# A change to a kernel

A Trainium2 kernel in Tile. Each change is traced through the code before it is run; then its result is given, and at the end why.

## The inputs

From the reference program:

~~~python
D_MODEL = 1024
BATCH = 1
SEQ = 512
DEPTH = 1
DEC_BATCH = 1
DEC_SEQ = 64
PAST_LEN = 1024
CHUNK = 64
D_MIX = D_MODEL
N_HEADS = 8
HEAD_DIM = 64
ATTN_DIM = N_HEADS * HEAD_DIM
IDX_HEADS = 8
IDX_DIM = 64
TOPK_MAX = 256
CONV_DIM = D_MIX - ATTN_DIM
CONV_WIDTH = 31
D_FF = 4 * D_MODEL
Q_BLOCK = CHUNK
EPS = 1e-6
NEG_INF = -1e30
PROJ_SIZES = (ATTN_DIM, ATTN_DIM, ATTN_DIM, IDX_HEADS * IDX_DIM, IDX_DIM, IDX_HEADS, CONV_DIM, CONV_DIM)
PROJ_DIM = int(sum(PROJ_SIZES))
PROJ_SPLITS = tuple(int(v) for v in np.cumsum(PROJ_SIZES)[:-1])
kernel_name = "hybrid_dsa_conformer_stream_step"
_drawn_inputs = setup_inputs
def setup_inputs(seed: int = 0) -> dict:
    key = jax.random.key(seed)
    ks = jax.random.split(key, 24)
    nrm = lambda k, shape, scale: jax.random.normal(k, shape, jnp.float32) * scale
    return {
        "x_prompt": nrm(ks[0], (BATCH, SEQ, D_MODEL), 1.0),
        "x_sample": nrm(ks[1], (DEC_BATCH, DEC_SEQ, D_MODEL), 1.0),
        "c_prompt": nrm(ks[2], (BATCH, D_MODEL), 1.0),
        "c_sample": nrm(ks[3], (DEC_BATCH, D_MODEL), 1.0),
        "cache_k": nrm(ks[4], (DEPTH, DEC_BATCH, PAST_LEN, N_HEADS, HEAD_DIM), 1.0),
        "cache_v": nrm(ks[5], (DEPTH, DEC_BATCH, PAST_LEN, N_HEADS, HEAD_DIM), 1.0),
        "cache_kidx": nrm(ks[6], (DEPTH, DEC_BATCH, PAST_LEN, IDX_DIM), 1.0),
        "state_conv": nrm(ks[7], (DEPTH, DEC_BATCH, CONV_WIDTH - 1, CONV_DIM), 0.5),
        "w_ada": nrm(ks[8], (DEPTH, D_MODEL, 6 * D_MODEL), 0.5 * D_MODEL ** -0.5),
        "b_ada": nrm(ks[9], (DEPTH, 6 * D_MODEL), 0.02),
        "norm1_g": 1.0 + nrm(ks[10], (DEPTH, D_MODEL), 0.02),
        "w_in": nrm(ks[11], (DEPTH, D_MODEL, PROJ_DIM), D_MODEL ** -0.5),
        "conv_w": nrm(ks[12], (DEPTH, CONV_WIDTH, CONV_DIM), CONV_WIDTH ** -0.5),
        "conv_b": nrm(ks[13], (DEPTH, CONV_DIM), 0.02),
        "conv_ln_g": 1.0 + nrm(ks[14], (DEPTH, CONV_DIM), 0.02),
        "conv_ln_b": nrm(ks[15], (DEPTH, CONV_DIM), 0.02),
        "w_out": nrm(ks[16], (DEPTH, D_MIX, D_MODEL), D_MIX ** -0.5),
        "norm2_g": 1.0 + nrm(ks[17], (DEPTH, D_MODEL), 0.02),
        "w_ff1": nrm(ks[18], (DEPTH, D_MODEL, D_FF), D_MODEL ** -0.5),
        "w_ff2": nrm(ks[19], (DEPTH, D_FF, D_MODEL), D_FF ** -0.5),
        "final_g": 1.0 + nrm(ks[20], (D_MODEL,), 0.02),
    }
def setup_inputs(seed=0):
    import zlib
    import numpy as np
    out = dict(_drawn_inputs(seed))
    spreads = {}
    factors = {'cache_k': 3.119,
     'norm1_g': 2.803,
     'conv_b': 8.0,
     'conv_ln_g': 26.945,
     'conv_ln_b': 25.196,
     'norm2_g': 6.245,
     'final_g': 8.379}
    for name, (base, spread) in spreads.items():
        noise = np.random.default_rng([zlib.crc32(name.encode()), seed]).standard_normal(out[name].shape)
        drawn = base * np.exp(spread * noise) if base else spread * noise
        out[name] = __import__('jax').numpy.asarray(drawn.astype(out[name].dtype))
    for name, factor in factors.items():
        out[name] = (out[name] * factor).astype(out[name].dtype)
    return out
~~~

## The kernel

This version passes the check below. Parts that the changes do not touch are left out, as marked.

~~~python
from contextlib import ExitStack
import concourse.bass as bass
import concourse.tile as tile
from concourse import mybir
from concourse._compat import with_exitstack
FT = mybir.dt.float32
FR = mybir.dt.float32r
BF = mybir.dt.bfloat16
I32 = mybir.dt.int32
AF = mybir.ActivationFunctionType
OP = mybir.AluOpType
AX = mybir.AxisListType
D = 1024
NK = 8
SEQ, SAMP = 512, 64
TOK = SEQ + SAMP
HALF = TOK // 2
JS = (slice(0, HALF), slice(HALF, TOK))
LS = (slice(0, 320), slice(320, TOK))
LT = ((0, 128), (128, 128), (256, 64), (320, 128), (448, 128))
SEGS = (((0, HALF, 0),), ((0, SEQ - HALF, 0), (SEQ - HALF, HALF, 1)))
PAST = 1024
KEYS = PAST + SAMP
KH = KEYS // 2
# ... lines 25 to 27 left out
FF = 4096
NP_ = 4
KP = FF // 128 // NP_
# ... lines 31 to 35 left out
UW = HALO + SEQ + HALO + SAMP
CW = UW - HALO
# ... lines 38 to 45 left out
C_Q, C_K, C_V, C_QI, C_KI, C_GA, C_GB = 0, 512, 1024, 1536, 2048, 2120, 2632
WI_SCALE = 0.3535533845424652 * 0.125
SH1, SC1, G1, SH2, SC2, G2 = range(6)
R_B, R_G1, R_G2, R_CB, R_LG, R_LB, R_N = 0, 48, 56, 64, 68, 72, 76
A, B, S = slice(0, 64), slice(64, 128), slice(SEQ, TOK)
def f(ap):
    return ap.bitcast(FT)
def pump(g, n):
    for _ in range(n):
# ... lines 55 to 59 left out
def step_kernel(ctx: ExitStack, tc: tile.TileContext, io):
    nc = tc.nc
    act, dve, pool, pe = nc.scalar, nc.vector, nc.gpsimd, nc.tensor
    def new_pool(stack, name, bufs=1):
        return stack.enter_context(tc.tile_pool(name=name, bufs=bufs, reuse_waits="tile"))
# ... lines 65 to 69 left out
    ps = ctx.enter_context(tc.tile_pool(name="ps", bufs=1, space=bass.MemoryType.PSUM))
    def mt(shape, dt, name, tag="m", bufs=2):
        return med.tile(shape, dt, name=name, tag=tag, bufs=bufs)
    def bank(tag, bufs):
        return ps.tile([128, 512], FT, name="ps_" + tag, tag=tag, bufs=bufs)
# ... lines 75 to 78 left out
    def p_tp():
        return bank("tp", 2)
    def p_av():
        return bank("av", 1)
    def copy_to(eng, out, in_, scale=None):
        if eng is act:
            act.activation(out, in_, AF.Copy, scale=1.0 if scale is None else scale)
        elif eng is pool:
            pool.tensor_scalar(out, in_, 1.0, 1.0, op0=OP.mult, op1=OP.mult)
        elif scale is None:
            eng.tensor_copy(out, in_)
        else:
            eng.tensor_scalar(out, in_, scale, None, op0=OP.mult)
    def sub(eng, out, a, b):
        eng.tensor_tensor(out, a, b, op=OP.subtract)
    x_p, x_s = io["x_prompt"][0], io["x_sample"][0]
    w_ada, w_in, w_out = io["w_ada"][0], io["w_in"][0], io["w_out"][0]
    w_ff1, w_ff2 = io["w_ff1"][0], io["w_ff2"][0]
# ... lines 97 to 102 left out
    for s, ap in enumerate((io["c_prompt"], io["c_sample"])):
# ... lines 104 to 107 left out
    for i in range(5):
        src, n = xtile(i)
        t = stp.tile([128, D], FT, name=f"xtok{i}")
        nc.sync.dma_start(t[:n], src)
        xt.append((t, n))
        for r, ap in parts[2 * i:2 * i + 2]:
            k = ap.shape[1] // 128
            nc.sync.dma_start(rows[r:r + k, :], ap.rearrange("o (n c) -> (o n) c", c=128))
    BLOCKS = ((0, 2), (2, 2), (4, 2), (6, 1), (7, 1))
    def load_block(b):
        f0, nf = BLOCKS[b]
        tiles = []
        for v in range(2):
            for kh in range(2):
                t = stp.tile([128, 4, 256], FT, name="ada", tag="ada", bufs=ADA)[:, :, :128 * nf]
                c0 = 1024 * v + 128 * f0
                nc.sync.dma_start(t, w_ada[512 * kh:512 * kh + 512, c0:c0 + 128 * nf].rearrange("(k p) c -> p k c", p=128))
                tiles.append(t)
        return tiles
    wraw = {}
    def load_w(name, src, r0, c0, n=128):
        raw = wgt.tile([128, NK, 128], FT, name="wraw", tag="wraw", bufs=3)
        nc.sync.dma_start(raw[:, :, :n], src[r0:r0 + 1024, c0:c0 + n].rearrange("(k p) c -> p k c", p=128))
        wraw[name] = (raw, n)
    def split_w(name, hi=None, lo=None, eng=pool):
        raw, n = wraw.pop(name)
        if hi is None:
            hi = wgt.tile([128, NK, 128], FR, name="whi", tag="whi", bufs=2)
            lo = wgt.tile([128, NK, 128], FR, name="wlo", tag="wlo", bufs=2)
        copy_to(act, hi[:, :, :n], raw[:, :, :n])
        sub(eng, lo[:, :, :n], raw[:, :, :n], f(hi[:, :, :n]))
# ... lines 139 to 150 left out
    ada.append(load_block(1))
    load_w("ga0", w_in, 0, C_GA)
    for b in (2, 3, 4):
        ada.append(load_block(b))
# ... lines 155 to 164 left out
    pa = mt([128, 128], FT, "pa")
# ... lines 166 to 172 left out
    cs = cst.tile([128, NK, 32], FT, name="cs")
    pool.memset(cs, 0.0)
    cols = cst.tile([128, 128], FT, name="cols")
    def columns():
        t = p_tp()
# ... lines 178 to 180 left out
        t = p_tp()
# ... lines 182 to 187 left out
    def mod_steps(g, f0, nf, operand):
        w = 128 * nf
        t = p_tp()
# ... lines 191 to 196 left out
        m = mt([128, 512], FT, "modrow", "mr", 1)
        copy_to(act, m[:, :w], t[:, :w])
        yield P["MODL"]
        t = p_tp()
        for c in range(nf):
            pe.matmul(t[:, 4 * c:4 * c + 4], lhsT=m[:, 128 * c:128 * c + 128], rhs=sel, start=True, stop=True)
        r = slice(f0, f0 + nf)
        src = t[:, :4 * nf].rearrange("p (c v s) -> p v s c", v=2, s=2)
        def both(c0):
            return cols[:, None, c0:c0 + nf].to_broadcast([128, 2, nf])
        for v in range(2):
            dve.tensor_tensor(mod[:, 2 * g + v, :, r], src[:, v], both(R_B + 16 * g + 8 * v + f0), op=OP.add)
# ... lines 209 to 212 left out
    hat = stp.tile([128, NK, TOK], FT, name="hat")
    def rms(i):
        t, n = xt[i]
        junk = mt([128, D], BF, "junk")
        r = ssq[:n, i:i + 1]
        act.activation(junk[:n], t[:n], AF.Square, accum_out=r)
# ... lines 219 to 228 left out
            copy_to(act if b else dve, hat[:, 4 * b:4 * b + 4, 128 * i:128 * i + n],
                    p[:, :4 * n].rearrange("p (k c) -> p k c", k=4))
    hT = []
    def modulate(k):
        h = big.tile([128, 2, TOK], FR, name="h", tag="b")
        full = mt([128, TOK], FT, "hfull")
        for s, r in ((0, slice(0, SEQ)), (1, S)):
            a, b = mod[:, SC1, s, k:k + 1], mod[:, SH1, s, k:k + 1]
            act.activation(h[:, 0, r], hat[:, k, r], AF.Identity, scale=a, bias=b)
            dve.tensor_scalar(full[:, r], hat[:, k, r], a, b, op0=OP.mult, op1=OP.add)
        sub(dve, h[:, 1, :], full, f(h[:, 0, :]))
        hT.append(h)
    def mm3(out, w, src, cs_, first, last):
        hi, lo = w
        pe.matmul(out, lhsT=hi, rhs=src[:, 0, cs_], start=first, stop=False)
        pe.matmul(out, lhsT=hi, rhs=src[:, 1, cs_], start=False, stop=False)
        pe.matmul(out, lhsT=lo, rhs=src[:, 0, cs_], start=False, stop=last)
    behind = [None]
    raws, ready, side, flags = [], [], [], set()
    def w_cols(c0):
        return w_in[:, c0:c0 + 128].rearrange("(k p) c -> p k c", p=128)
    def w_rows(hf, mm):
        return w_out[512 * hf:512 * hf + 512, 256 * mm:256 * mm + 256].rearrange("(k p) c -> p k c", p=128)
    def f_rows(src, r0, c0):
        return src[r0:r0 + 1024, c0:c0 + 128].rearrange("(k p) c -> p k c", p=128)
    order = [w_cols(C_QI + 128 * p) for p in range(4)]
    for c in (1, 2, 3):
        order += [w_cols(C_GB + 128 * c), w_cols(C_GA + 128 * c)]
    for p in range(4):
        order += [w_cols(c0 + 128 * p) for c0 in (C_V, C_K, C_Q)]
# ... lines 259 to 271 stand in the diff
        if raws:
            raw = raws.pop(0)
            hi, lo = stay.pop(0)() if len(stay) > len(raws) + len(order) else [
                wgt.tile([128, 1024], FR, name=nm, tag=nm, bufs=2) for nm in ("whi", "wlo")]
            for c in (slice(0, 512), slice(512, 1024)):
                copy_to(act, hi[:, c], raw[:, c])
                behind[0] = (second[0] if c.start else pool).tensor_tensor(lo[:, c], raw[:, c], f(hi[:, c]), op=OP.subtract).ins
            ready.append((hi, lo))
    def take():
        fetch()
        w = ready.pop(0)
        split()
        return w
    def spawn(g, wait=1):
        side.append([wait, g])
    def tick():
        for e in list(side):
            e[0] -= 1
            if e[0] <= 0:
                try:
                    e[0] = next(e[1]) or 1
                except StopIteration:
                    side.remove(e)
    def until(cond):
        while not cond():
            tick()
    def mtile(evac):
        hi, lo = take()
        for j in range(2):
            t = p_acc()
            for k in range(NK):
                c = slice(128 * k, 128 * k + 128)
                mm3(t[:, :HALF], (hi[:, c], lo[:, c]), hT[k], JS[j], k == 0, k == NK - 1)
                tick()
            evac(j, t[:, :HALF], JS[j])
    def evac_stack(dst, scale):
        def go(j, p, cs_):
            copy_to(act, dst[A, 0, cs_], p[A], scale)
            copy_to(act, dst[B, 1, cs_], p[B], scale)
            for o, s, hi in ((dst[B, 0, cs_], A, dst[A, 0, cs_]), (dst[A, 1, cs_], B, dst[B, 1, cs_])):
                if scale is None:
                    sub(dve, o, p[s], f(hi))
# ... lines 314 to 316 left out
    kiw = mt([128, TOK], FT, "kiw")
    kip = big.tile([128, 2, TOK], FR, name="kip", tag="b")
    def evac_ki(j, p, cs_):
# ... lines 320 to 322 left out
        sub(dve, kip[A, 1, cs_], p[A], f(kip[A, 0, cs_]))
        sub(dve, kip[B, 1, cs_], p[A], f(kip[A, 0, cs_]))
    banks = []
    fw = {}
    def first_w(m, eng):
        hl = [stp.tile([128, NK, 128], FR, name=f"fw{m}{z}") for z in range(2)]
# ... lines 329 to 338 left out
    def products(k, *ms):
        h = hT[k]
        for i in ((0, 1), (2,)):
            for m in ms:
                hi, lo, n = fw[m]
                for j in range(2):
                    t = banks[2 * m + j][:n, :HALF]
                    for z in i:
                        w, x = ((hi, 0), (lo, 0), (hi, 1))[z]
                        pe.matmul(t, lhsT=w[:, k, :n], rhs=h[:, x, JS[j]], start=k + z == 0, stop=k == NK - 1 and z == 2)
# ... lines 349 to 352 left out
    def conv_setup():
        t = p_tp()
# ... lines 355 to 358 left out
        for b in range(16):
            for s in range(4):
                pe.matmul(t[32 * s:32 * s + 32, 8 * b:8 * b + 8], lhsT=small[:, 0, 32 * b:32 * b + 32],
                          rhs=ident[:, 32 * s:32 * s + 8], start=True, stop=True, tile_position=(0, 32 * s), skip_group_check=True)
# ... lines 363 to 379 left out
    def step(*todo):
        if not banks:
            banks.extend([p_acc(), p_acc(), p_acc(), p_lg(), p_lg(), p_av()])
        for e in todo:
            if isinstance(e, int):
# ... lines 385 to 399 left out
    fetch()
    fetch()
# ... lines 402 to 405 left out
    split()
    step((5, 1), (5, 2), (6, 0), (7, 0))
    for j in range(2):
        evac_ki(j, banks[j][:, :HALF], JS[j])
# ... lines 410 to 414 left out
    drm = mid.enter_context(tc.tile_pool(name="drm", bufs=1, space=bass.MemoryType.DRAM))
    def dt_(shape, dt, name):
        return mdp.tile(shape, dt, name=name, tag="d", bufs=7)
    def conv_pe(c):
# ... lines 419 to 421 left out
        ud = drm.tile([128, UW + 4], FT, name="ud", tag="ud", bufs=2)
# ... lines 423 to 425 left out
        for h in range(3):
            rps.append(dt_([128, 4, RW], FT, "rep"))
# ... lines 428 to 430 left out
        for h in range(3):
            t = p_av()
            for g in range(8):
                for cg in range(4):
                    pe.matmul(t[32 * cg:32 * cg + 32, :CT], lhsT=wd[:, 8 * cg + g, :], rhs=rps[h][:, cg, 4 * g:4 * g + CT],
                              start=g == 0, stop=g == 7, tile_position=(0, 32 * cg), skip_group_check=True)
# ... lines 437 to 442 left out
    def glu_evac(c):
        u[c] = mdp.tile([128, UW + 4], FT, name="u", tag="u", bufs=4)
# ... lines 445 to 448 left out
        sig = mt([128, TOK], FT, "sig", "m", 2)
        def evac_gb(j, p, cs_):
            act.activation(sig[:, cs_], p, AF.Sigmoid)
        def evac_ga(j, p, cs_):
            for a, b, s in SEGS[j]:
                o = HALO + HALF * j + a + HALO * s
                dve.tensor_tensor(u[c][:, o:o + b - a], p[:, a:b], sig[:, HALF * j + a:HALF * j + b], op=OP.mult)
        return evac_gb, evac_ga
    def conv_state(c):
        t = p_tp()
        for s, o in enumerate((SEQ, SEQ + HALO + SAMP)):
            pe.transpose(t[:HALO, 128 * s:128 * s + 128], u[c][:, o:o + HALO], ident)
        m = mt([128, 2, 128], FT, "cso")
        copy_to(act, m[:HALO], t[:HALO, :256].rearrange("p (s x) -> p s x", s=2))
        for s, nm in enumerate(("conv_prompt", "conv_sample")):
# ... lines 464 to 471 left out
    def conv_taps(c):
        for j in range(W):
            src, w = u[c][:, j:j + CW], cw[:, c, j:j + 1]
            if j == 0:
                dve.tensor_scalar(yc[c], src, w, cols[:, R_CB + c:R_CB + c + 1], op0=OP.mult, op1=OP.add)
            else:
                dve.scalar_tensor_tensor(yc[c], src, w, yc[c], op0=OP.mult, op1=OP.add)
            yield
    ev = glu_evac(0)
    for e, o in zip(ev, (2, 4)):
        for j in range(2):
            e(j, banks[o + j][:, :HALF], JS[j])
    qi = [big.tile([128, 2, TOK], FR, name="qi", tag="b") for _ in range(4)]
    diag = mdp.tile([128, 12, 128], FR, name="diag")
# ... lines 486 to 488 left out
    kic = [dt_([128, 1024], FR, "kic") for _ in range(2)]
    score = [None] + [mdp.tile([128, 512], FT, name="score", tag="pT", bufs=4)[:, :NKEY[i]] for i in (1, 2, 3)]
    dm = [mdp.tile([128, NKEY[i]], FR, name=f"dm{i}") for i in range(4)]
    def keys():
        t = p_tp()
# ... lines 494 to 505 left out
        for b in range(2):
            t = p_tp()
            for c in range(4):
                pe.transpose(t[:, 128 * c:128 * c + 128], ckr[:, 4 * b + c].rearrange("p a d -> p (a d)"), ident)
            r = slice(512 * b, 512 * b + 512)
            copy_to(act, kic[0][:, r], t)
            sub(dve, kic[1][:, r], t, f(kic[0][:, r]))
# ... lines 513 to 518 left out
    def scores():
        qis = dt_([128, 4, 2, SAMP], FR, "qis")
        sacc = dt_([128, KEYS], FT, "sacc")
        sful.append(big.tile([128, KH], FT, name="sful", tag="b"))
        def prompt(h):
            for i in (1, 2, 3):
# ... lines 525 to 529 left out
                r = mt([128, 512], FT, "relu")
                act.activation(r[:, :n], t[:, :n], AF.Relu)
# ... lines 532 to 538 left out
        def sample(p):
            r = dt_([128, KEYS], FT, "srelu")
            lhs = qis[:, p].rearrange("p s t -> p (s t)")
            for c, (a, b) in enumerate(CH):
                t = p_lg() if c < 2 else p_tp()
# ... lines 544 to 546 left out
                act.activation(r[:, a:b], t[:, :b - a], AF.Relu)
# ... lines 548 to 552 left out
        def total():
            for a, b, bank_ in ((0, 512, p_lg), (512, KH, p_tp)):
                t = bank_()
                for s in range(2):
                    pe.matmul(t[64 * s:64 * s + 64, :b - a], lhsT=par[:, :64], rhs=sacc[:, KH * s + a:KH * s + b], start=True,
                              stop=True, tile_position=(0, 64 * s), skip_group_check=True)
# ... lines 559 to 561 left out
        for p in range(4):
            while qdone[0] < p + 1:
# ... lines 564 to 574 left out
    def distance(i):
        n = NKEY[i]
        d = mdp.tile([128, 512], FT, name="dist", tag="pr", bufs=2)[:, :n]
# ... lines 578 to 582 left out
    def topk_prompt():
        def steps(*ts):
            m8 = [sml.tile([128, 8], FT, name="m8", tag="m8") for _ in ts]
# ... lines 586 to 589 left out
        def penalty(i):
            n = NKEY[i]
            pen = mt([128, 512], FT, "pen")
# ... lines 593 to 606 left out
    low = [29, 27, 25, 24] + list(range(22, -1, -2))
    dms = []
    def topk_sample(sful):
# ... lines 610 to 614 left out
        dms.append(big.tile([128, KEYS], FR, name="dms", tag="b"))
        gc = mdp.tile([128, 2, KH], BF, name="gc", tag="sp", bufs=1)
        eq, cum = gc[:, 0], gc[:, 1].bitcast(mybir.dt.int16)
        def swap(dst, src):
            for o, i in ((A, B), (B, A)):
                dve.tensor_scalar(dst[o], src[i], -1.0, None, op0=OP.mult)
        def count(thr, op):
# ... lines 622 to 730 left out
    def attn_prompt(p):
        while p not in st or ("qkv", p) not in flags or ("dm", 1) not in flags:
# ... lines 733 to 758 left out
        def values(i):
            av = p_av()
            pts = [probT.pop(2 * i + s) for s in range(2)]
            for c in range(i + 1):
                for s in range(2):
                    pe.matmul(av[64 * s:64 * s + 64, :128], lhsT=vt[:, c, 64 * s:64 * s + 64],
                              rhs=pts[s][:, 128 * c:128 * c + 128], start=c == 0, stop=c == i, tile_position=(0, 64 * s),
                              skip_group_check=True)
# ... lines 767 to 780 left out
    def attn_sample(p):
        def load(nm, c):
            t = mdp.tile([128, 4, 128], FT, name="ct", tag="ct", bufs=2)
            src = io[nm][0, 0].rearrange("(i p) h d -> p i (h d)", p=128)
# ... lines 785 to 793 left out
        def kturn(c):
# ... lines 795 to 797 left out
            kk[c] = mdp.tile([128, 2, 512], FR, name="kT", tag="kT", bufs=1)
            copy_to(act, kk[c][:, 0], t)
            sub(dve, kk[c][:, 1], t, f(kk[c][:, 0]))
        def logits(c):
# ... lines 802 to 804 left out
            k = kk.pop(c)
            for x, (ql, kl) in enumerate(((0, 0), (0, 1), (1, 0))):
# ... lines 807 to 824 left out
        for b, (a, e) in enumerate(CH):
            t = p_tp()
# ... lines 827 to 830 left out
            pT = mdp.tile([128, 512], FT, name="sprobT", tag="pT", bufs=4)
            copy_to(act if b else dve, pT[:n, :128 * w], t[:n, :128 * w])
            pTs.append((pT, n, w))
            yield P["TT"]
        av = p_av()
        for b, (pT, n, w) in enumerate(pTs):
            for c in range(w):
                for s in range(2):
                    lhs = cv[b][:, c, 64 * s:64 * s + 64] if b < 2 else vsn[:, 128 * p + 64 * s:128 * p + 64 * s + 64]
                    pe.matmul(av[64 * s:64 * s + 64, :64], lhsT=lhs, rhs=pT[:n, 128 * c + 64 * s:128 * c + 64 * s + 64],
                              start=b + c == 0, stop=b == 2, tile_position=(0, 64 * s), skip_group_check=True)
        copy_to(act, mixT[p][:, 0, S], av[:, :64])
        sub(dve, mixT[p][:, 1, S], av[:, :64], f(mixT[p][:, 0, S]))
        flags.add(("sample", p))
        yield
    def mod_rest():
        def load(g, fb):
            tl = []
            for v in range(2):
                t = mdp.tile([128, NK, 128], FT, name="ada2", tag="ada2", bufs=2)
                c0 = 2048 * g + 1024 * v + 128 * fb
                nc.sync.dma_start(t, w_ada[:, c0:c0 + 128].rearrange("(k p) c -> p k c", p=128))
                tl.append(t)
            return tl
        todo = [(g, fb) for g in (1, 2) for fb in range(8)]
        nxt = load(*todo[0])
        yield P["MOD"]
        for i, (g, fb) in enumerate(todo):
            yield from mod_steps(g, fb, 1, lambda v, kh, kk: nxt[v][:, 4 * kh + kk, :])
            if i + 1 < len(todo):
                nxt = load(*todo[i + 1])
            yield P["MOD"]
        flags.add("mod")
    def spread(acc, scale, dst, dg):
        t = p_tp()
# ... lines 866 to 869 left out
        r = sml.tile([128, 8], FT, name="rs", tag="rs", bufs=2)[:, :5]
# ... lines 871 to 875 left out
        ta, tb = p_tp(), p_tp()
        pe.matmul(ta, lhsT=ones, rhs=dg[:, :SEQ], start=True, stop=True)
        pe.matmul(tb[:, :SAMP], lhsT=ones, rhs=dg[:, SEQ:TOK], start=True, stop=True)
# ... lines 879 to 882 left out
    def conv_norm():
        while "taps" not in flags:
            yield
        sm = mdp.tile([128, UW + 4], FT, name="csum", tag="u", bufs=4)
# ... lines 887 to 890 left out
        YR = ((0, SEQ, 0), (SEQ, TOK, SEQ + HALO))
# ... lines 892 to 894 left out
        s2 = mdp.tile([128, UW + 4], FT, name="csq", tag="u", bufs=4)
        for c in range(4):
            for (a, b, o), t in zip(YR, mean):
                sub(dve, yc[c][:, a:b], yc[c][:, o:o + b - a], t[:, :b - a])
            sq = sm if c else s2
            act.activation(sq[:, :TOK], yc[c][:, :TOK], AF.Square)
            if c:
                pool.tensor_tensor(s2[:, :TOK], s2[:, :TOK], sm[:, :TOK], op=OP.add)
        yield P["CN2"]
        yield from spread(s2[:, :TOK], 1.0 / 512.0, sm[:, :TOK], s2[:, :640])
        for c in range(4):
            y = yc[c][:, :TOK]
            dve.tensor_tensor(y, y, sm[:, :TOK], op=OP.mult)
            act.activation(y, y, AF.Silu, bias=cols[:, R_LB + c:R_LB + c + 1], scale=cols[:, R_LG + c:R_LG + c + 1])
        flags.add("norm")
    def mix_conv():
        for c in range(4):
            m = big.tile([128, 2, TOK], FR, name="mixc", tag="b")
            copy_to(act, m[:, 0], yc[c][:, :TOK])
            sub(dve, m[:, 1], yc[c][:, :TOK], f(m[:, 0]))
            mixC.append(m)
    x1 = []
    def residual_in():
        for _ in range(4):
            x1.append(big.tile([128, 2, TOK], FT, name="x1", tag="b"))
        todo = [(b, i) for b in range(2) for i in range(5)]
        xs = []
        def load():
            if todo:
                b, i = todo.pop(0)
                src, n = xtile(i)
                t = dt_([128, 512], FT, "xre")
                nc.sync.dma_start(t[:n], src[:, 512 * b:512 * b + 512])
                xs.append((t, n))
        load()
        load()
        for b in range(2):
            for i in range(5):
                t, n = xs.pop(0)
                q = p_tp()
# ... lines 935 to 942 left out
    def residual(t, r, m, g):
        xm = x1[m // 2][:, m % 2]
        for s, a, b in ((0, r.start, min(r.stop, SEQ)), (1, max(r.start, SEQ), r.stop)):
            if a < b:
                dve.scalar_tensor_tensor(xm[:, a:b], t[:, a - r.start:b - r.start], mod[:, g, s, m:m + 1], xm[:, a:b],
                                         op0=OP.mult, op1=OP.add)
    def out_half(src, done):
        late = []
        for mm in range(4):
            hi, lo = take()
            for m in (2 * mm, 2 * mm + 1):
                for j in range(2):
                    t = p_acc()
                    for k in range(4):
                        c = slice(256 * k + 128 * (m % 2), 256 * k + 128 * (m % 2) + 128)
                        mm3(t[:, :HALF], (hi[:, c], lo[:, c]), src[k], JS[j], k == 0, k == 3)
                        tick()
                    late.append((t, JS[j], m, G1))
                    if ("x1", m // 4) not in flags and len(late) == 3:
                        until(lambda: ("x1", m // 4) in flags)
                    if ("x1", m // 4) in flags:
                        while late:
                            residual(*late.pop(0))
                    done(m, j)
    def prepare():
        for i, b in enumerate(low):
# ... lines 969 to 978 left out
        for p in range(4):
            for s in range(2):
                r = slice(64 * s, 64 * s + 64)
# ... lines 982 to 986 left out
    def convs_pe():
        for c in PEC:
            while "scores" not in flags or ("glu", c) not in flags:
# ... lines 990 to 992 left out
    def convs():
        taps = [conv_taps(c) for c in range(4)]
        yield P["S0"]
        for _ in range(P["T0"]):
            next(taps[0])
            yield P["TPE"]
        while "prompt" not in flags:
            yield
        for c in VEC:
            for _ in range(W - P["T0"] if c == 0 else W):
# ... lines 1003 to 1033 left out
    ffp = new_pool(late, "ff")
    def ft_(shape, dt, name):
        return ffp.tile(shape, dt, name=name, tag="d", bufs=23)
# ... lines 1037 to 1040 left out
    s2 = ft_([128, TOK], FT, "s2x")
    h2 = [ft_([128, 2, TOK + 2], FR, "h2") for _ in range(NK)]
    for m, h in enumerate(h2):
        copy_to(act, h[:, 0, TOK:], mod[:, SH2, :, m])
    for m, h in enumerate(h2):
        sub(dve, h[:, 1, TOK:], mod[:, SH2, :, m], f(h[:, 0, TOK:]))
    owed = []
    def settle():
        while owed:
            owed.pop(0)()
    def norm2(m, j):
        xm, h, r = x1[m // 2][:, m % 2], h2[m], JS[j]
        settle()
        q = p_tp()[:, :HALF]
        segs = [(slice(HALF * j + o, HALF * j + e), mod[:, SC2, s, m:m + 1]) for o, e, s in SEGS[j]]
        for c, a in segs:
            act.activation(h[:, 0, c], xm[:, c], AF.Copy, scale=a)
        act.activation(q, xm[:, r], AF.Square)
        def rest():
            for c, a in segs:
                dve.scalar_tensor_tensor(h[:, 1, c], xm[:, c], a, f(h[:, 0, c]), op0=OP.mult, op1=OP.subtract)
            if m == 0:
                copy_to(dve, s2[:, r], q)
            else:
                dve.tensor_tensor(s2[:, r], q, s2[:, r], op=OP.add)
        owed.append(rest)
    out_half(mixT, norm2)
    settle()
    rbc = ft_([128, TOK], FT, "rbc")
    dg = ft_([128, 640], FT, "dg2")
    turns = [0]
    def p_ff():
        turns[0] += 1
        return (p_av, p_lg, p_lg, p_acc, p_acc, p_acc)[turns[0] % 6]()
    def weight():
        return [w.rearrange("p (k c) -> p k c", k=NK) for w in take()]
    def group(t, w, src, r, ks):
        for k in ks:
            mm3(t, (w[0][:, k], w[1][:, k]), src[k], r, k == 0, k == NK - 1)
    FRONT, LAST = range(NK - 1), range(NK - 1, NK)
    JX = (slice(0, HALF), slice(HALF, TOK + 2))
    def ff1(ts, parts=(range(NK),)):
        w = weight()
        for ks in parts:
            for j in (1, 0):
                if j not in ts:
                    ts[j] = p_ff()[:, :HALF + 2 * j]
                group(ts[j], w, h2, JX[j], ks)
            yield
    def ff1_evac(ts):
        a = ft_([128, 2, TOK], FR, "a")
        z = mt([128, TOK], FT, "z")
        bs = sml.tile([128, 2], FT, name="bs", tag="bs")
        copy_to(dve, bs, ts[1][:, HALF:HALF + 2])
        def half(j):
            r, q = JS[j], ts[j][:, :HALF]
            dve.tensor_tensor(z[:, r], q, rbc[:, r], op=OP.mult)
            settle()
            for o, e, s in SEGS[j]:
                y = z[:, HALF * j + o:HALF * j + e]
                act.activation(y, y, AF.Relu, bias=bs[:, s:s + 1])
            act.activation(q, z[:, r], AF.Square)
            def rest():
                copy_to(dve, a[:, 0, r], q)
                sub(dve, a[:, 1, r], q, f(a[:, 0, r]))
            owed.append(rest)
# ... lines 1107 to 1110 left out
    OPS = ("11", "12", "22", "s1", "s2", "s3", "s4")
    ops = {}
    def normalize(i):
        full[i] = ft_([128, 2, TOK], FT, "full")
        for z in range(2):
            m, y = i + 4 * z, full[i][:, z]
            dve.tensor_tensor(y, x1[m // 2][:, m % 2], rbc, op=OP.mult)
            for r, s in ((slice(0, SEQ), 0), (S, 1)):
                act.activation(y[:, r], y[:, r], AF.Identity, scale=mod[:, SC2, s, m:m + 1], bias=mod[:, SH2, s, m:m + 1])
    def operands():
        for n, o in enumerate(OPS):
            ops[o] = [big.tile([128, 2, TOK], FR, name="op", tag="b") if 2 * n + e < 9 else ft_([128, 2, TOK], FR, "op")
                      for e in range(2)]
        for i in range(4):
            a11, a21 = full[i][:, 0, JS[0]], full[i][:, 0, JS[1]]
            a12, a22 = full[i][:, 1, JS[0]], full[i][:, 1, JS[1]]
            t = ft_([128, 4, HALF], FT, "sums")
            c = slice(HALF * (i % 2), HALF * (i % 2) + HALF)
            def put(o, src):
                x = ops[o][i // 2]
                copy_to(act, x[:, 0, c], src)
                sub(dve, x[:, 1, c], src, f(x[:, 0, c]))
            dve.tensor_tensor(t[:, 0], a21, a22, op=OP.add)
            sub(dve, a21, a11, a21)
            sub(dve, t[:, 1], t[:, 0], a11)
            sub(dve, t[:, 2], a12, t[:, 1])
            yield
            put("11", a11)
            put("12", a12)
            yield
            put("22", a22)
            put("s3", a21)
            yield
            put("s1", t[:, 0])
# ... lines 1145 to 1258 stand in the diff
        fetch()
        fetch(spare)
        w = ready.pop(0)
        if m == NK - 2:
            split()
        return [v.rearrange("p (k c) -> p k c", k=NK) for v in w]
    def first_layer():
        t0, t1 = {}, {}
        g = ff1(t0, (FRONT, LAST))
        scales = spread(s2, 1.0 / D, rbc, dg)
        next(g)
        pump(scales, 1)
        pump(g, 2)
        pump(ff1(t1), 2)
        pump(scales, 2)
        a_ = [ff1_evac(t0)]
        t2 = {}
        pump(ff1(t2), 2)
        a_ += [ff1_evac(t1), ff1_evac(t2)]
        while len(a_) < KP:
            t = {}
            pump(ff1(t), 2)
            a_.append(ff1_evac(t))
            if len(a_) in (4, 5, 6, 7):
                normalize(len(a_) - 4)
        settle()
        return a_
    def second_layer(ws, ms, a_, rs):
        gs = [(m, r, p_ff()[:, :r.stop - r.start]) for m in ms for r in rs]
        for m, r, t in gs:
            group(t, ws[m], a_, r, FRONT)
# ... lines 1290 to 1298 stand in the diff
                second_layer(ws, (m,), a_, JS[::-1])
                pump(prep, 2)
            else:
                for r in JS:
                    t = p_ff()[:, :HALF]
# ... lines 1304 to 1317 stand in the diff
    nc.sync.dma_start(fg, bass.AP(tensor=g.tensor, offset=g.offset, ap=[[0, 128], [1, D]]))
    fs = cst.tile([128, 5, 8], FT, name="fs")
    def final(i, o, n, ks, y, p):
        t = p()
        w = 128 * len(ks)
        for c, k in enumerate(ks):
            pe.transpose(t[:n, 128 * c:128 * c + 128], x1[k // 2][:, k % 2, o:o + n], ident)
        r = slice(128 * ks[0], 128 * ks[0] + w)
        dve.tensor_tensor(y[:n, r], t[:n, :w], fg[:n, r], op=OP.mult)
        junk = mt([128, 512], FT, "junk2")
        act.activation(junk[:n, :w], t[:n, :w], AF.Square, accum_out=fs[:n, i, ks[0] // 2:ks[0] // 2 + 1])
    def finish(i0, i1, ys):
        n = LT[i0][1]
        v = fs[:n, i0:i1]
        dve.tensor_reduce(v[:, :, 4:5], v[:, :, :4], axis=AX.X, op=OP.add)
        act.activation(v[:, :, 5:6], v[:, :, 4:5], AF.Sqrt, bias=eps[:n], scale=1.0 / D)
        dve.reciprocal(v[:, :, 6:7], v[:, :, 5:6])
        for i, y in zip(range(i0, i1), ys):
            o = LT[i][0]
            dve.tensor_scalar(y[:n, :512], y[:n, :512], fs[:n, i, 6:7], None, op0=OP.mult)
            act.activation(y[:n, 512:], y[:n, 512:], AF.Copy, scale=fs[:n, i, 6:7])
            for c in (slice(0, 512), slice(512, D)):
                if o < SEQ:
                    nc.sync.dma_start(io["y_prompt"][0, o:min(o + n, SEQ), c], y[:min(n, SEQ - o), c])
                if o + n > SEQ:
                    nc.sync.dma_start(io["y_sample"][0, :, c], y[SEQ - o:n, c])
    pool.memset(fs, 0.0)
    ws = [weight(), weight()]
    second_layer(ws, (0, 1), a_, LS[:1])
    for m in range(2, NK):
        ws.append(weight())
        t = p_ff()[:, :320]
        group(t, ws[m], a_, LS[0], range(NK))
        residual(t, LS[0], m, G2)
    ys = [ft_([128, D], FT, "y") for _ in range(2)]
    for m in range(NK):
        t = p_ff()[:, :TOK - 320]
        group(t, ws[m], a_, LS[1], range(NK))
        residual(t, LS[1], m, G2)
        if m < 3:
            o, n = LT[m]
            y = ft_([128, D], FT, "y")
            final(m, o, n, (0, 1, 2, 3), y, p_lg)
            final(m, o, n, (4, 5, 6, 7), y, p_tp)
            finish(m, m + 1, (y,))
        for ks in ((0, 1, 2, 3), (4, 5, 6), (7,)):
            if ks[-1] == m:
                for i, p in ((3, p_lg), (4, p_tp)):
# ... lines 1366 to 1368 left out
_INS = ["x_prompt", "x_sample", "c_prompt", "c_sample", "cache_k", "cache_v", "cache_kidx", "state_conv", "w_ada",
        "b_ada", "norm1_g", "w_in", "conv_w", "conv_b", "conv_ln_g", "conv_ln_b", "w_out", "norm2_g", "w_ff1",
        "w_ff2", "final_g"]
# ... lines 1372 to 1375 left out
def kernel(**inputs):
# ... lines 1377 to 1381 left out
    for name in _INS:
# ... lines 1383 to 1386 left out
        io[name] = nc.dram_tensor(name, a.shape, mybir.dt.from_np(a.dtype), kind="ExternalInput").ap()
    for name, shape in _OUTS:
        io[name] = nc.dram_tensor(name, shape, FT, kind="ExternalOutput").ap()
# ... lines 1390 to 1392 left out
    return tuple(r.results[0][name] for name, _ in _OUTS)
~~~

## The check

Each version is built for the chip and then run in the instruction-level simulator with its race detector on. The run must end, and the outputs must be finite and agree with the reference within bounds. A version can fail by a data race, a semaphore race, a deadlock, NaN or inf, wrong values, a read of memory that it has not written, or a refusal by the build. The simulator fills memory that was never written with NaN and refuses most reads of bytes that still belong to an earlier tile. Tile gives a tile its slot at its first write; tiles of one tag take their slots in the order in which the code first writes them, while other ready work may be reordered; a deadlock over slots is found when the kernel is built.

## Change 1, to the kernel above

~~~diff
--- before.py
+++ after.py
@@ -259,13 +259,22 @@
     order += [w_rows(hf, mm) for hf in (1, 0) for mm in range(4)]
     for part in range(NP_):
         order += [f_rows(w_ff1, 0, 128 * (KP * part + m)) for m in range(KP)]
-        order += [f_rows(w_ff2, 128 * KP * part, 128 * m) for m in range(NK)]
+        if part in (0, NP_ - 1):
+            order += [f_rows(w_ff2, 128 * KP * part, 128 * m) for m in range(NK)]
+        else:
+            for m in range(NK):
+                v = w_ff2[128 * KP * part:128 * KP * part + 1024, 128 * m:128 * m + 128].rearrange("(k e p) c -> p e k c", p=128, e=2)
+                order.append([v[:, 0], v[:, 1]])
     stay = []
     def fetch(home=None):
         if order:
             raw = home() if home else wgt.tile([128, 1024], FT, name="wraw", tag="wraw", bufs=3)
             src = order.pop(0)
-            nc.sync.dma_start(raw.rearrange("p (k c) -> p k c", k=src.shape[1]), src)
+            if not isinstance(src, list):
+                src = [src]
+            w = 1024 // len(src)
+            for e, v in enumerate(src):
+                nc.sync.dma_start(raw[:, w * e:w * e + w].rearrange("p (k c) -> p k c", k=v.shape[1]), v)
             raws.append(raw)
     second = [pool]
     def split():
@@ -1145,114 +1154,191 @@
             put("s2", t[:, 1])
             put("s4", t[:, 2])
             yield
+    def spare():
+        return ft_([128, 1024], FT, "wraw2")
     pairs, blocks = {}, {}
+    KINDS = [("in", 1), ("out", 1), ("in", 2), ("out", 2), ("in", 3)]
+    PAIRS = KP // 2
+    line = []
+    for n, (kind, part) in enumerate(KINDS):
+        o = PAIRS * n
+        if kind == "out":
+            line += [(o, 0), (o + 1, 0), (o, 2), (o, 1), (o, 4), (o, 3), (o + 1, 2), (o, 5), (o, 6),
+                     (o + 1, 1), (o + 1, 4), (o + 1, 3), (o + 2, 0), (o + 1, 5), (o + 1, 6)]
+            line += [(o + 2, b) for b in range(1, 7)] + [(o + 3, b) for b in range(7)]
+        else:
+            line += [(o + q, b) for q in range(PAIRS) for b in range(7)]
+    END = len(line)
+    due, count = {}, [0]
+    def at(g, rank, fn, *args):
+        count[0] += 1
+        due.setdefault(g, []).append((rank, count[0], fn, args))
+    def perform(g):
+        while due.get(g):
+            due[g].sort(key=lambda e: e[:2])
+            _, _, fn, args = due[g].pop(0)
+            fn(*args)
     def bring(q):
-        b0, b1 = raws.pop(0), raws.pop(0)
-        x = p_tp()
-        copy_to(act, x, b1[:, :512])
-        pairs[q] = [b0[:, :512], b0[:, 512:], b1[:, :512], b1[:, 512:], x]
-    def sums(q, n):
-        if n == 2:
-            pairs[q].append(p_tp())
-        b11, b21, b12, b22, x, *y = pairs[q]
-        out, u, v = ((b12, b22, x), (x, x, b11), (y and y[0], b22, x), (y and y[0], b21, y and y[0]))[n]
-        sub(dve, out, u, v)
+        if q not in pairs:
+            pairs[q] = [raws.pop(0), raws.pop(0), None, None]
+        return pairs[q]
+    def half_of(q, n):
+        b0, b1 = bring(q)[:2]
+        return (b0[:, :512], b0[:, 512:], b1[:, :512], b1[:, 512:])[n]
+    def sum1(q):
+        bring(q)[2] = ft_([128, 512], FT, "wsum")
+        sub(pool, pairs[q][2], half_of(q, 2), half_of(q, 0))
+    def sum2(q):
+        x = pairs[q][3] = p_tp()
+        copy_to(act, x, half_of(q, 3))
+        sub(dve, x, x, pairs[q][2])
+    def sum3(q):
+        b12 = half_of(q, 2)
+        sub(pool, b12, half_of(q, 3), b12)
+    def sum4(q):
+        x = pairs[q][3]
+        sub(dve, x, half_of(q, 1), x)
     def block(g):
-        q, b = g // 7, g % 7
-        b11, b21, b12, b22, x, y = pairs[q] if len(pairs[q]) == 6 else pairs[q] + [None]
-        src = (b11, y, b21, b12, x, y, b22)[b]
+        q, b = line[g]
+        src = pairs[q][3 if b in (1, 5) else 2] if b in (1, 4, 5) else half_of(q, {0: 0, 2: 1, 3: 2, 6: 3}[b])
         nm = ("whi", "wlo")[g % 2]
         w = blocks[g] = wgt.tile([128, 1024], FR, name=nm, tag=nm, bufs=2).rearrange("p (z c) -> p z c", z=2)
         copy_to(act, w[:, 0], src)
-        return lambda: sub(dve if b in (1, 4, 5) else pool, w[:, 1], src, f(w[:, 0]))
+        return lambda: sub(dve if b in (1, 5) else pool, w[:, 1], src, f(w[:, 0]))
+    def block_at(g, h):
+        late_ = []
+        at(g, 1, lambda: late_.append(block(h)))
+        at(g, 9, lambda: late_.pop()())
+    for h, (q, b) in enumerate(line):
+        g = h - 3 if h != 2 else 0
+        block_at(g, h)
+        if b == 1:
+            at(h - 6, 0, sum1, q)
+            at(h - 4, 8, sum2, q)
+        if b == 3:
+            at(h - 5, 0, sum3, q)
+        if b == 5:
+            at(h - 6, 8, sum4, q)
+    for q in range(len(KINDS) * PAIRS):
+        at(7 * q + 1, 9, fetch)
+        if q < len(KINDS) * PAIRS - 2:
+            at(7 * q + 1, 9, fetch, spare)
+    def last_split():
+        second[0] = dve
+        split()
+        second[0] = pool
+    at(END - 2, 9, last_split)
     MOVING = ("11", "s2", "12", "s3", "s1", "22", "s4")
+    opa = {}
     def early(n):
-        if n == 0:
-            bring(0)
-            sums(0, 0)
-            sums(0, 1)
-        else:
-            sums(0, 2)
-            for g in range(2):
-                block(g)()
-    def made(q, a, r):
-        act.activation(q, q, AF.Relu)
-        act.activation(q, q, AF.Square)
-        copy_to(act, a[:, 0, r], q)
-        owed.append(lambda: sub(dve, a[:, 1, r], q, f(a[:, 0, r])))
-    def fast_layer():
-        a_ = []
-        end = 7 * (KP // 2)
-        bk = old = None
-        for g in range(end + 2):
-            q, s = g // 7, g % 7
-            if s == 0:
-                old, bk = bk, {}
-            if g < end:
-                if s in (0, 1, 4):
-                    bk[s] = p_ff()[:, :HALF]
-                t = bk[(0, 1, 0, 1, 4, 1, 4)[s]]
-                w, x = blocks.pop(g), ops[MOVING[s]]
-                for k in range(4):
-                    c = slice(128 * k, 128 * k + 128)
-                    r = slice(HALF * (k % 2), HALF * (k % 2) + HALF)
-                    for n, (z, y) in enumerate(((0, 0), (0, 1), (1, 0))):
-                        pe.matmul(t, lhsT=w[:, z, c], rhs=x[k // 2][:, y, r], start=s in (0, 1, 4) and k + n == 0,
-                                  stop=k == 3 and n == 2, skip_group_check=True)
-            if s == 1 and g < end:
-                bk["y"] = mt([128, 2, HALF], FT, "y3")
-                copy_to(act, bk["y"][:, 0], bk[0])
-            todo = [block(h) for h in ((2, 3) if g == 0 else (g + 3,)) if h < end]
-            if s == 0 and old:
-                dve.tensor_tensor(old[4], old[4], old["u"], op=OP.add)
-                settle()
-                made(old[1], a_[-2], JS[1])
-            if s == 1 and old:
-                settle()
-                made(old[4], a_[-1], JS[0])
-            if g >= end:
-                continue
-            if s == 1:
-                sums(q, 3)
-            if s == 2:
-                bk["u"] = mt([128, 2, HALF], FT, "u2")[:, 0]
-                dve.tensor_tensor(bk["u"], bk[1], bk["y"][:, 0], op=OP.add)
-            if s == 3:
+        for g in ((-5,), (-3, -2), (-1,))[n]:
+            perform(g)
+    def small_(name):
+        return ffp.tile([128, HALF], FT, name=name, tag="va", bufs=2)
+    def into(o, i):
+        if i % 2 == 0:
+            opa[o, i // 2] = ft_([128, 2, TOK], FR, "opa")
+        c = slice(HALF * (i % 2), HALF * (i % 2) + HALF)
+        x = opa[o, i // 2]
+        return x[:, 0, c], x[:, 1, c]
+    def fast(first, a_=None):
+        kind, part = KINDS[first // PAIRS]
+        bk = [{} for _ in range(PAIRS)]
+        g0 = 7 * first
+        for g in range(g0, g0 + 7 * PAIRS):
+            Q, b = line[g]
+            i = Q - first
+            k_ = bk[i]
+            if b in (0, 1, 4):
+                k_[b] = p_ff()[:, :HALF]
+            t = k_[(0, 1, 0, 1, 4, 1, 4)[b]]
+            w = blocks.pop(g)
+            for k in range(4):
+                c = slice(128 * k, 128 * k + 128)
+                r = slice(HALF * (k % 2), HALF * (k % 2) + HALF)
+                x = ops[MOVING[b]][k // 2] if kind == "in" else opa[MOVING[b], k // 2]
+                for n, (z, y) in enumerate(((0, 0), (0, 1), (1, 0))):
+                    pe.matmul(t, lhsT=w[:, z, c], rhs=x[:, y, r], start=b in (0, 1, 4) and k + n == 0,
+                              stop=k == 3 and n == 2, skip_group_check=True)
+            evac(g, b, i, k_, kind, a_, kind == "in" and a_ is None and i == PAIRS - 1)
+            perform(g)
+    HOME = {"11": (0, 0), "22": (1, 1), "21": (0, 1), "12": (1, 0)}
+    def evac(g, b, i, k_, kind, a_, hurry):
+        h = int(not hurry)
+        summed = kind == "in" and a_ is None
+        def add(out, x, y):
+            dve.tensor_tensor(out, x, y, op=OP.add)
+        def rise(key):
+            act.activation(k_[key], k_[key], AF.Relu)
+            act.activation(k_[key], k_[key], AF.Square)
+            if summed and key == 0:
+                k_["a"] = small_("va")
+                copy_to(act, k_["a"], k_[0])
+        def pieces(d, rank, key, o, e=1):
+            to = []
+            def high():
+                if summed:
+                    to.extend(into(o, i))
+                else:
+                    t, j = a_[2 * i + HOME[o][0]], JS[HOME[o][1]]
+                    to.extend((t[:, 0, j], t[:, 1, j]))
+                copy_to(act, to[0], k_[key])
+            def low():
+                sub(dve, to[1], k_[key], f(to[0]))
+            at(g + d, rank, high)
+            at(g + d + e, 3 if e else rank + 1, low)
+        def result(d, key, o):
+            if kind == "out":
+                at(g + 1, 2, lambda: residual(k_[key], JS[HOME[o][1]], 2 * i + HOME[o][0], G2))
+                return
+            at(g + d, 2, rise, key)
+            if o != "21" or not summed:
+                pieces(d, 2, key, o)
+        def keep():
+            k_["y"] = mt([128, 2, HALF], FT, "y3")
+            copy_to(act, k_["y"][:, 0], k_[0])
+        def second_():
+            k_["u"] = small_("u2") if kind == "out" else mt([128, 2, HALF], FT, "u2")[:, 0]
+            add(k_["u"], k_[1], k_["y"][:, 0])
+        def third():
+            add(k_["y"][:, 1], k_[1], k_["y"][:, 0])
+        def fourth():
+            k_[5] = p_ff()[:, :HALF]
+            add(k_[5], k_[4], k_["y"][:, 1])
+        def sums():
+            add(k_[5], k_[5], k_["b"])
+            sub(dve, k_["a"], k_[5], k_["a"])
+            sub(dve, k_[0], k_[0], k_["b"])
+        turned = kind == "out" and i < 2
+        if b == 0:
+            at(g + 1, 0, keep)
+        if b == 1:
+            at(g + 1, 0, second_)
+        if b == 2:
+            if kind == "in" and not summed:
                 a_ += [ft_([128, 2, TOK], FR, "a") for _ in range(2)]
-                made(bk[0], a_[-2], JS[0])
-                late_ = owed.pop()
-            if s == 4:
-                dve.tensor_tensor(bk["y"][:, 1], bk[1], bk["y"][:, 0], op=OP.add)
-                owed.append(late_)
-            if s == 5:
-                bk[5] = p_ff()[:, :HALF]
-                dve.tensor_tensor(bk[5], bk[4], bk["y"][:, 1], op=OP.add)
-            if s == 6:
-                made(bk[5], a_[-1], JS[1])
-                late_ = owed.pop()
-                dve.tensor_tensor(bk[1], bk[1], bk["y"][:, 0], op=OP.add)
-                owed.append(late_)
-            if s in (2, 4):
-                settle()
-            if q + 1 < KP // 2 and s in (2, 3, 4):
-                if s == 2:
-                    bring(q + 1)
-                for n in {2: (), 3: (0, 1), 4: (2,)}[s]:
-                    sums(q + 1, n)
-            for e in todo:
-                e()
-            if s == 4:
-                fetch()
-                if q < KP // 2 - 2:
-                    fetch(spare)
-            if q == KP // 2 - 1 and s == 5:
-                second[0] = dve
-                split()
-                second[0] = pool
-        settle()
-        return a_
-    def spare():
-        return ft_([128, 1024], FT, "wraw2")
+            result(1, 0, "11")
+        if b == 3:
+            at(g + 1, 0, third)
+        if b == (3 if turned else 4):
+            at(g + 1, 1, fourth)
+            result(2, 5, "22")
+        if b == 5:
+            if summed:
+                k_["b"] = ffp.tile([128, HALF], FT, name="vb", tag="vb")
+            key = "b" if summed else 1
+            at(g + 1, 0, lambda: add(k_[key], k_[1], k_["y"][:, 0]))
+            result(2, key, "21")
+            if summed:
+                at(g + 2 + h, 4, sums)
+                for o, key in (("s2", "a"), ("s1", 5), ("s3", 0)):
+                    pieces(3 + h, 5, key, o, h)
+        if b == 6:
+            at(g + 1, 0, lambda: add(k_[4], k_[4], k_["u"]))
+            result(1 + h, 4, "12")
+            if summed:
+                at(g + 2 + 2 * h, 7, lambda: sub(dve, k_[4], k_[4], k_["a"]))
+                pieces(3 + 2 * h, 5, 4, "s4", h)
     def weight2(m):
         if m < NK - 2:
             return weight()
@@ -1290,9 +1376,9 @@
         for m, r, t in gs:
             group(t, ws[m], a_, r, LAST)
             residual(t, r, m, G2)
-    for part in range(NP_ - 1):
-        a_ = fast_layer() if part else first_layer()
-        prep = iter(()) if part else operands()
+    if True:
+        a_ = first_layer()
+        prep = operands()
         for m in range(NK):
             ws = {m: weight2(m)}
             if m == 0:
@@ -1304,14 +1390,18 @@
                     group(t, ws[m], a_, r, range(NK))
                     residual(t, r, m, G2)
                     pump(prep, 1 + (m < 3))
-                    if m == NK - 2 + (r is JS[0]) and m >= NK - 2:
-                        early(m - NK + 2)
+                    if m == NK - 1 or m == NK - 2 and r is JS[1]:
+                        early((m == NK - 1) + (m == NK - 1 and r is JS[1]))
     def kept(m):
         if m >= 4:
             return [big.tile([128, 1024], FR, name="wl", tag="b") for _ in range(2)]
         return [ft_([128, 1024], FR, "wl") for _ in range(2)]
     stay += [lambda m=m: kept(m) for m in range(NK)]
-    a_ = fast_layer()
+    a_ = []
+    for n in range(len(KINDS)):
+        fast(PAIRS * n, a_ if n == len(KINDS) - 1 else None)
+    for g in range(END, END + 4):
+        perform(g)
     second[0] = dve
     fg = ft_([128, D], FT, "fg")
     g = io["final_g"]
~~~

### Trace

1. Hunks in order.
   - `order`: for parts 1 and 2, `w_ff2` entries become lists of two half views; `fetch` issues one DMA per half into `raw` (tags `wraw`, `d`).
   - `bring`, `sum1` to `sum4`, `block`, `block_at`: weight sums move to a schedule `due`; new tile `wsum` (tag `d`), one `p_tp` bank per pair, `whi`/`wlo` blocks.
   - `early` runs steps -5, then -3 and -2, then -1.
   - `small_` (tag `va`, 2 slots of 1152 bytes), `vb` (tag `vb`), `opa` (tag `d`).
   - `fast` and `evac` replace `fast_layer`: matmuls into `p_ff` banks, deferred evacuations.
   - The driver: part 0 as before, then five calls of `fast`, then a tail over `END` to `END + 3`.

2. Fetch halves. `rearrange("(k e p) c -> p e k c", p=128, e=2)` on 1024 rows gives k=4, so `v[:, 0]` is `[128, 4, 128]` with chunks 0, 2, 4, 6. `w = 1024 // 2 = 512`, and the two DMAs fill columns 0:512 and 512:1024. Activations are stored by `into` with `opa[o, i // 2]` at half `i % 2`, so pair i is contraction chunk i, and the even/odd split fits `HOME`. This closes.

3. Weight schedule. KP = 8, PAIRS = 4, `line` has 140 entries; an "out" list has 15 + 6 + 7 = 28.
   First trips: h=1 gives `sum1` at -5, `sum2` at -3; h=0 a block at -3, h=1 a block at -2; h=3 `sum3` at -2; h=5 `sum4` at -1; h=2 and h=3 blocks at 0. `early(0)` to `early(2)` cover -5, -3, -2 and -1.
   Does `sum4` overwrite the bank before block b=1 has been split? Block b=1 ends at 7q-2, rank 9, and `sum4` comes at 7q-1. For out pair o+1, b=1 (index 9) has its block at index 6 and `sum4` is at index 7. Closed.
   `sum3` rewrites half 2 at 7q-2, after `sum1` read it at 7q-5. Closed.

4. Operands of the sums. `sum1` and `sum3` on pool read and write SBUF only. `sum2` and `sum4` on dve take one PSUM input each. The low half of b=1 and b=5, whose source is in PSUM, goes to dve, the others to pool. The Trainium skill's PSUM page forbids GpSimd in PSUM and allows VectorE one PSUM tensor input; both are kept.

5. Slots of `whi`/`wlo`. Block h is made at h-3 and shares a slot with block h-4, whose matmul was issued at h-4. Closed. Raws: each step 7q+1 fetches one `wraw` and, while q < 18, one spare; 18·2 + 2 = 38 fetches plus the ones brought in by part 0. Pair q is first used at about 7q-5 and fetched at 7q-13. Closed.

6. Tag `d`, 23 slots. Operands take 5 (14 tiles, 9 of them in tag `b`), `opa` 7·2 = 14, spares at most 3 at 7q+1, and `wsum` 1, since `wsum` of pair q ends at 7q+1 and the next begins at 7q+2. The total is 23, which just fits if no other `d` tile persists; lines 1037 to 1040 are left out. No overflow is shown.

7. Tags `m` and `va`. In an "in" part `y3` lives 7q+1 to 7q+6 and `u2` 7q+2 to 7q+7, two slots. In "out", `y3` of o lives index 1 to 8, of o+1 2 to 14, of o+2 from 13: two at a time. `va` lives 7q+4 to 7q+10 in a summed part, within its two slots. Closed. Growth is 3456 bytes; the total cannot be formed.

8. `evac`, branch b == 5, first trip g=5 of part 1 (`kind == "in"`, `a_ is None`, so `summed` is true). The lines are:
   `k_["b"] = ffp.tile([128, HALF], FT, name="vb", tag="vb")`
   `key = "b" if summed else 1`
   `at(g + 1, 0, lambda: add(k_[key], k_[1], k_["y"][:, 0]))`
   `result(2, key, "21")`
   then, under `if summed:`, `for o, key in (("s2", "a"), ("s1", 5), ("s3", 0)):`.
   Which `key` does the lambda see? It names the local variable `key` of `evac` and is only stored by `at`; `perform` calls it at g+1 = 6, after `evac` has returned. The `for` loop in the same function rebinds that same `key`, and it ends at 0. `rise` and `pieces` have parameters of their own named `key`, so they do not touch it. `args` is empty, so nothing freezes the value at registration.

9. Consequence. At step 6 the lambda runs `add(k_[0], k_[1], k_["y"][:, 0])`. That overwrites bank `k_[0]`, and the tile `k_["b"]` is not written. `result(2, key, "21")` was called immediately, with `key` still "b", so `at(7, 2, rise, "b")` is stored. Step 7 then runs `act.activation(k_["b"], k_["b"], AF.Relu)`, in place on a tile that has had no write.

10. Does any other line fill `vb` first? Its users are `rise`, and `sums` at g+3 = 8: `add(k_[5], k_[5], k_["b"])` and `sub(dve, k_[0], k_[0], k_["b"])`, both reads. `into` writes `opa`, and `pieces` for "21" is skipped when `summed`. The first touch is therefore the Relu's read. Those bytes hold the simulator's NaN fill or an earlier tile's data. No schedule can supply a write, since no instruction for it exists.

11. Remaining places. In the unsummed and "out" cases `key = 1` and no loop rebinds it, so the lambda does what its text says. The lambdas under b == 6 and in `result` use `k_[4]` or a parameter `key` of their own call, which stays fixed. The other effect, `k_[0]` overwritten by `k_[1] + y`, would make the s3 operand wrong, but it comes into use later. The tail steps `END` to `END + 3` only drain `due`.

12. Weighing. The slot and bank counts hold as far as the printed lines show. The late-bound `key` is certain on every schedule, in the first pair of the first "in" part. It is met first as the Relu's read of the never written `vb` tile; NaN or wrong values would only follow if that read were let through. The forecast is a read of unwritten memory.

Verdict before the run: it reads memory that it has not written, or goes out of bounds (chance of passing: 3 in 100).

### Result

The version read memory that it had not written, or went out of bounds.

~~~text
RuntimeError: Attempt to read data for sbuf tensor vb_6920 (id: 680) accessed memory that's potentially conflicting with
  - kT_4986 (line 807, id: 533)
~~~

## Trying a fix

Steps 8 to 10 of the trace found this. The message's `vb_6920` is the tile behind `k_["b"]`, read without ever being written; the conflicting `kT_4986` is the earlier tile whose bytes it took. The loop's target must stop rebinding `key`. No other printed deferred lambda has its variable rebound.

~~~diff
--- before.py
+++ after.py
@@ -1332,6 +1332,6 @@
             if summed:
                 at(g + 2 + h, 4, sums)
-                for o, key in (("s2", "a"), ("s1", 5), ("s3", 0)):
-                    pieces(3 + h, 5, key, o, h)
+                for o, source in (("s2", "a"), ("s1", 5), ("s3", 0)):
+                    pieces(3 + h, 5, source, o, h)
         if b == 6:
             at(g + 1, 0, lambda: add(k_[4], k_[4], k_["u"]))
~~~

With the loop using `source`, `key` stays "b" in a summed part, so the add at g+1 writes `vb` before the Relu at g+2 and leaves bank `k_[0]` intact. The hurried last pair has its sums at rank 4, after the low piece of "22" at rank 3. The patch adds no tile. Left-out users of tag `d`, whose count is already 23, and accuracy over two summed parts remain the risks; the printed order favours a pass. Chance of passing: 77 in 100.

The patched version passed the check.

The run confirms that a loop target other than `key` lets the add write `vb` before its first read; the accuracy over two summed parts and the space in tag `d`, which the forecast left open over left-out lines, held as well. The patched version was not run on a chip. The patch cures the fault, adds no order or tile, gives up no overlap and keeps the whole change.

## Why change 1 failed

The rule comes from the code: a Python lambda looks up a free variable when it is called, while an argument is taken when the call is made. `at` only stores the lambda, so `perform` sees the last value that `evac` gave the name, whereas `result(2, key, "21")` has already passed its own value on.

Before the change `fast_layer` added the block sums directly, and the lambdas that it stored, from `made` and `block`, named no parameter or local variable that was rebound later.

A chip would be harmed too (not run): by the code the block sum is never put in `vb`, and `k_[0]`, an operand of `s3`, is overwritten.

The trace in hindsight. Steps 8 to 10 decided it.

Step 7 is false in "`va` lives 7q+4 to 7q+10": `result(1, 0, "11")` at b == 2 puts `rise` at 7q+3. The next tile starts at 7q+10, so two slots still suffice.

Step 6 is false for "out" pairs in "ends at 7q+1 and the next begins at 7q+2": with indices from the part's start, pair o ends at 1 and the next begins at 3; pair o+1 ends at 7 and the next begins at 9. They still do not overlap.

The step numbers in steps 3 and 5 likewise miss some "out" pairs. Pair o has `sum1` at index -3 and `sum3` at 0, not 7q-5 and 7q-2, and pair o+1 is first brought by its b == 0 block at index -2, which is 7q-9 and not "about 7q-5". `sum1` still comes before `sum3`, and the fetch at 7q-13 still comes before the first use.

Step 6's total rested on left-out lines; that change 1 was built and reached its run settles that slot doubt. The second effect named in step 9, on `k_[0]`, is absent in the patched version.

To carry over. When a change defers work through lambdas stored in a schedule, check each free variable for a later rebinding in the same function, loop targets included. Then confirm that the deferred write still reaches the tile that the next stored step reads.
